# A change to a kernel

A Trainium2 kernel in raw Bass. Each change is traced through the code before it is run; then its result is given, and at the end why.

## The inputs

From the reference program:

~~~python
D_MODEL = 1024
BATCH = 1
SEQ = 256
DEPTH = 2
HEAD_DIM_ATTN = 64
N_HEADS_SB = 8
N_HEADS_DIL = 8
WIDTH_SB = N_HEADS_SB * HEAD_DIM_ATTN
WIDTH_DIL = N_HEADS_DIL * HEAD_DIM_ATTN
ATTN_WIDTH = WIDTH_SB + WIDTH_DIL
DIL_CONFIGS = ((128, 1), (512, 4), (2048, 16))
Q_BLOCK = 128
NUM_BUCKETS = 32
MAX_DISTANCE = 2048
N_HEADS_MLSTM = 8
HEAD_DIM_MLSTM = D_MODEL // N_HEADS_MLSTM
MLSTM_WIDTH = N_HEADS_MLSTM * HEAD_DIM_MLSTM
MLSTM_CHUNK = 128
CONV_WIDTH = 4
FORGET_BIAS_LO = 3.0
FORGET_BIAS_HI = 6.0
D_FF = 2816
N_EVEN = (DEPTH + 1) // 2
N_ODD = DEPTH // 2
EPS = 1e-6
N_EVEN_2 = (DEPTH + 1) // 2
N_ODD_2 = DEPTH // 2
HEAD_DIM = 64
NEG = -1e30
BIG = 1e30
NORM_EPS = 1e-6
N_BUCKETS = 32
MAX_DISTANCE_2 = 1024
N_BIAS_HEADS = 8
NSA_HEADS = 8
NSA_KV_HEADS = 2
NSA_GROUP = NSA_HEADS // NSA_KV_HEADS
CMP_LEN = 32
CMP_STRIDE = 16
CMP_HIDDEN = 256
SLC_BLOCK = 64
SLC_TOPN = 16
NSA_WINDOW = 512
NSA_QBLOCK = 128
MOBA_HEADS = 8
MOBA_BLOCK = 256
MOBA_TOPK = 3
MLA_HEADS = 4
def setup_inputs(seed=0):
    out = dict(first_inputs(seed))
    for name, value in second_inputs(seed + 1).items():
        if name != "x":
            out[name + "_2"] = value
    return out
def setup_inputs(seed=0):
    import zlib
    import numpy as np
    out = dict(_drawn_inputs(seed))
    spreads = {}
    factors = {'mlstm_head_g': 3.473,
     'rel_table_2': 3.129,
     'final_norm_2': 8.362,
     'norm_mix_2': 8.0,
     'norm_ffn_2': 3.498,
     'nsa_pos_k_2': 8.0,
     'nsa_pos_v_2': 8.0,
     'nsa_ck_w1_2': 4.53,
     'nsa_ck_w2_2': 5.074,
     'mla_q_norm_2': 8.0,
     'mla_kv_norm_2': 8.0,
     'mla_w_q_up_2': 3.111,
     'swa_sinks_2': 46.57}
    for name, (base, spread) in spreads.items():
        noise = np.random.default_rng([zlib.crc32(name.encode()), seed]).standard_normal(out[name].shape)
        drawn = base * np.exp(spread * noise) if base else spread * noise
        out[name] = jnp.asarray(drawn.astype(out[name].dtype))
    for name, factor in factors.items():
        out[name] = (out[name] * factor).astype(out[name].dtype)
    return out
~~~

## The kernel

This version passes the check below. Parts that the changes do not touch are left out, as marked.

~~~python
import math
from contextlib import ExitStack
import numpy as np
import concourse.bass as bass
from concourse import mybir
F32 = mybir.dt.float32
F32R = mybir.dt.float32r
ALU = mybir.AluOpType
ACT = mybir.ActivationFunctionType
AX = mybir.AxisListType
P = 128
T = 256
TT = T // P
D = 1024
KT = D // P
# ... lines 16 to 19 left out
E = 16
FE = 512
# ... lines 22 to 27 left out
PARTS = 4
GAINBUFS = 4
# ... lines 30 to 32 left out
WINDOWS = 5
SLOTS_ALL = WINDOWS * P
BLOCKS = 20
# ... lines 36 to 57 left out
    for at, mask in ((C_MSTRICT, j > p), (C_MINCL, j >= p)):
# ... lines 59 to 91 left out
def build(nc, I, out):
    ctx = ExitStack()
    with ctx:
        def sb(name, shape, dt=F32):
            return ctx.enter_context(nc.sbuf_tensor(name, shape, dt))
        def sem(name):
            return ctx.enter_context(nc.semaphore(name))
# ... lines 99 to 118 left out
        hh = [sb(f"hh{i}", [P, 2, T], F32R) for i in range(2)]
        hl = [sb(f"hl{i}", [P, 2, T], F32R) for i in range(2)]
# ... lines 121 to 123 left out
        rw_high = sb("router_high", [P, P], F32R)
        rw_low = sb("router_low", [P, P], F32R)
        stat = sb("stat", [P, 8])
        order = sb("group_order", [P, 4], mybir.dt.int32)
        psum = ctx.enter_context(nc.psum_tensor("psum", [P, 8, 512], F32))
# ... lines 129 to 138 left out
        piece_used = sem("piece_used")
# ... lines 140 to 172 left out
        tile_done = sem("token_tile_done")
# ... lines 174 to 186 left out
        route_pe, route_act, route_dve = trio("router")
# ... lines 188 to 192 left out
        gathered, gather_high, gather_low = sem("gathered"), sem("gather_high"), sem("gather_low")
        moe_gated, moe_hidden, moe_turned = sem("moe_gated"), sem("moe_hidden"), sem("moe_turned")
# ... lines 195 to 200 stand in the diff
        def slot(n, shape):
            k, w = shape
# ... lines 203 to 222 left out
        GU, DN, GUM = (KT, 256), (2, D), (KT // 2, FE)
# ... lines 224 to 229 left out
        def parts(n, shape):
            k, w = shape
            return [b[:, 0:k * w].rearrange("p (k w) -> p k w", k=k) for b in (wh[n % PARTS], low[n % RING])]
# ... lines 233 to 238 left out
        def moe_index(which, q, half):
            if which == "d":
                return 4 + 6 * q + 4 + half if q < E - 1 else 6 * E - 2 + half
            return (0 if q == 0 else 4 + 6 * (q - 1)) + (2 if which == "u" else 0) + half
# ... lines 243 to 247 left out
        def block_of(q, w):
            return 5 * (q // 4) + w
        def before(q, w):
            b = block_of(q, w)
            return b - 5 if w == 1 else b - 2 if w == 2 else b - 1
# ... lines 253 to 284 left out
        def t2(at, scale=1.0):
# ... lines 286 to 315 left out
        PROJ_AT, at = {}, 0
# ... lines 317 to 319 left out
        def pair_heads(qat, kat):
            def parts(h):
                p0 = 64 * (h % 2)
                return [(big[p0:p0 + 64, qat + (h // 2) * T:qat + (h // 2 + 1) * T],
                         big[p0:p0 + 64, kat + (h // 2) * T:kat + (h // 2 + 1) * T])]
            return parts
        def group_heads(qat, kat):
            def parts(h):
                p0, g = 64 * (h // 4), h % 4
                return [(big[p0:p0 + 64, qat + g * T:qat + (g + 1) * T], big[p0:p0 + 64, kat:kat + T])]
# ... lines 330 to 334 left out
        def soft(parts, v, heads, dv, dst, bias=True, scale=1.0, pad=None, gate=None):
# ... lines 336 to 348 left out
        at, steps = 0, 0
# ... lines 350 to 352 left out
        STAGES = []
# ... lines 354 to 421 left out
        ada_w = [big[:, SLOT * i:SLOT * (i + 1)].rearrange("p (k n) -> p k n", k=KT) for i in range(2)]
        ada_sum = [big[:, 2 * SLOT + D * i:2 * SLOT + D * (i + 1)] for i in range(2)]
        ada_bias = aux[0:1, 0:D]
        ADA_TURNS = {0: [(0, 0)], 1: [(0, 3)], 2: [(1, 0)], 3: [(1, 3)]}
# ... lines 426 to 432 stand in the diff
            if not JOINED[s]:
                eng.drain().then_inc(crossed, 1)
                eng.wait_ge(crossed, CROSSED[s])
        block = ctx.enter_context(nc.Block())
        @block.sync
        def _(sp):
            def load(n, src, shape):
                if n >= RING:
                    sp.wait_ge(piece_used, n - RING + 1)
                sp.dma_start(slot(n, shape), src).then_inc(loaded[n % RING], 16)
# ... lines 443 to 453 left out
            sp.dma_start(x[:, :, :], I["x"][0].rearrange("(t p) d -> p t d", p=P)).then_inc(x_in, 16)
            sp.dma_start(const[:, :], I["const"]).then_inc(const_in, 16)
            for kind, what, more in stream:
# ... lines 457 to 459 left out
                elif kind == "ffn":
                    chunked(n, lambda which, c: ffn_chunk(which, *what, c), more)
# ... lines 462 to 469 stand in the diff
        @block.gpsimd
        def _(pool):
# ... lines 472 to 487 left out
            def adaln(layer, first):
# ... lines 489 to 502 left out
                for j in range(rounds):
                    turn, r = j // 4, j % 4
                    q, total = q0 + turn, ada_sum[turn % 2]
# ... lines 506 to 515 left out
                    if r == 3:
                        pool.wait_ge(ada_bias_in, 16 * (q + 1))
                        step(17 * q + 17, total[0:1, :], total[0:1, :], ada_bias, ALU.add)
                        pool.dma_start(modpart[layer][first + turn], total).then_inc(ada_out, 16)
# ... lines 520 to 573 left out
        PIECE0, n_piece, extra = [], 0, iter(())
# ... lines 575 to 594 left out
        def early_lows(s):
            return 1 if STAGES[s - 1][0] == "turn" else len(early(s))
        def ran(s, *names):
            return sum(n in names for n, _, _ in STAGES[:s])
# ... lines 599 to 604 stand in the diff
            return sum(n == "residual" and a[0] == "gate" for n, a, _ in STAGES[:s])
        GAIN0 = [sum(u for _, _, u in STAGES[:s]) for s in range(len(STAGES))]
# ... lines 607 to 609 left out
        def wait_gain(eng, g):
            eng.wait_ge(gain_in[g % GAINBUFS], 16 * (g // GAINBUFS + 1))
        GB, UB = 4, 6
        route = aux
        GA, UA, YA = (4, 0), (5, 1), (6, 2)
# ... lines 615 to 618 left out
        bias_cols = biasT[:, :, :].rearrange("p h w -> p (h w)")
        y_sum = [bias_cols[:, D * w:D * (w + 1)] if w < 3 else wide[:, :, :, :].rearrange("p a h w -> p (a h w)")
# ... lines 621 to 627 stand in the diff
            if part == 1:
                return x23, 2, 2, (2, 3, 6, 7), 2
# ... lines 630 to 646 left out
        def _(pe):
            def mm(out_, lhsT, rhs, start, stop, **kw):
                return pe.matmul(out_, lhsT, rhs, start=start, stop=stop, **kw)
            def piece_in(n):
                pe.wait_ge(loaded[n % RING], slot_count(n))
            def used(last, n):
                last.then_inc(piece_used, 1)
                pe.wait_ge(piece_used, n + 1)
                pe.nop().then_inc(split, 1)
            def split_in(n):
                pe.wait_ge(split, n + 1)
            def three(out_, stationary, moving, first, last):
                (sh, sl), (mh, ml) = stationary, moving
                mm(out_, sh, mh, first, False)
                mm(out_, sh, ml, False, False)
                return mm(out_, sl, mh, False, last)
            def both(ap, *index):
                return [a[index] for a in ap]
            xs = (xh, xl)
# ... lines 666 to 692 left out
            def ffn(s, k, chunks):
                n0 = PIECE0[s]
# ... lines 695 to 757 left out
            def outproj(s, k):
# ... lines 759 to 803 left out
            def soft_attention(s, k, name):
                a = SOFT[name]
                h0, s0, n, dv = a["head0"], a["step0"], a["steps"], a["dv"]
                def scores(h):
# ... lines 808 to 811 left out
                    parts = a["parts"](h)
# ... lines 813 to 891 left out
            def residual(s, k, kind, coef):
# ... lines 893 to 951 left out
            def latent(s, k):
# ... lines 953 to 978 left out
                for h in range(MH):
                    for t in range(TT):
                        at = (h % 2) * T + t * P
                        pe.transpose(psum[:, 2 + h // 2, at:at + P], qm[:, t, h, 0:P], ident)
                        pe.transpose(psum[:, 4 + h // 2, at:at + P], vmla[:, t, h, 0:P], ident)
                        last = pe.transpose(psum[0:64, 6 + h // 2, at:at + P], qm[:, t, h, P:P + 64], ident)
                for t in range(TT):
# ... lines 986 to 996 stand in the diff
                pe.wait_ge(route_dve, k + 1)
                chosen = route[:, 592:600].rearrange("p (t g) -> p t g", t=TT)
# ... lines 999 to 1003 left out
                mm(psum[:, 5, 8:12], ones, chosen[:, 1], False, True).then_inc(route_pe, 1)
            def gather(k, part):
# ... lines 1006 to 1009 left out
                for j, bank in enumerate(banks):
                    if part == 1:
                        pe.wait_ge(gather_low, gather_count(k, 0, j))
                    elif part == 2:
                        pe.wait_ge(moe_gated, BLOCKS * k + 2)
                    for i in range(per):
                        kt, w = per * j + i, width * P
# ... lines 1017 to 1022 left out
            def weights_of_slots(k):
                for w in range(WINDOWS):
                    for t in range(TT):
                        last = mm(psum[:, 5, 16 + 4 * w:20 + 4 * w], onehot[:, t, w, :].bitcast(F32),
                                  route[:, R_LOC + 4 * t:R_LOC + 4 * t + 4], t == 0, t == TT - 1)
                last.then_inc(slot_weights, 1)
            def moe(s, k, layer):
                n0, b0 = PIECE0[s], BLOCKS * k
                def gate_up(q):
                    for which, banks in (("g", GA), ("u", UA)):
                        for half in range(2):
                            n = n0 + moe_index(which, q, half)
                            split_in(n)
                            piece = parts(n, GUM)
                            for w in windows_of(q):
                                if half == 0 and which == "g":
# ... lines 1039 to 1042 left out
                                    if before(q, w) >= 0:
                                        pe.wait_ge(moe_gated, b0 + before(q, w) + 1)
                                if half == 0 and which == "u":
                                    if q == 0:
                                        pe.wait_ge(slot_weights_out, k + 1)
                                    if before(q, w) >= 0:
                                        pe.wait_ge(moe_low, b0 + before(q, w) + 1)
                                for i in range(KT // 2):
                                    kt = i + half * KT // 2
# ... lines 1052 to 1057 stand in the diff
                        split_in(n)
                        piece = parts(n, DN)
                        for w in windows_of(q):
                            if half == 0:
                                pe.wait_ge(moe_low, b0 + block_of(q, w) + 1)
                                if before(q, w) >= 0:
                                    pe.wait_ge(moe_added, b0 + before(q, w) + 1)
                            h = [a[w == 1][:, :, :].rearrange("p f t -> p (f t)") for a in (hh, hl)]
                            for i in range(2):
                                f = 2 * half + i
                                for side in range(2):
                                    last = three(psum[:, YA[w == 1] + side, :],
                                                 both(h, slice(0, P), slice(f * P, (f + 1) * P)),
                                                 both(piece, slice(0, P), i, slice(side * 512, (side + 1) * 512)),
                                                 f == 0, f == 3)
                        last.then_inc(piece_used, 1)
                def turn_hidden(q):
                    for w in windows_of(q):
                        pe.wait_ge(moe_hidden, b0 + block_of(q, w) + 1)
                        h = hT[w == 1][:, :, :].rearrange("p f t -> p (f t)")
                        for f in range(4):
                            last = pe.transpose(psum[:, UA[w == 1], f * P:(f + 1) * P], h[:, f * P:(f + 1) * P], ident)
                        last.then_inc(moe_turned, 1)
                def turn_slots():
                    pe.wait_ge(moe_gated, b0 + 2)
                    pe.wait_ge(moe_low, b0 + 2)
                    pe.wait_ge(moe_added, b0 + 2)
                    for w in range(WINDOWS):
                        for t in range(TT):
                            at = T * w + P * t
# ... lines 1088 to 1095 stand in the diff
                    for t in range(TT):
                        for side in range(2):
# ... lines 1098 to 1108 stand in the diff
                    gate_up(q)
                    if q == 0:
# ... lines 1111 to 1117 left out
                    if q == E - 2:
                        give_back(0)
# ... lines 1120 to 1128 stand in the diff
                   "router": router}
            pe.wait_ge(const_in, 16)
            for s, (name, args, _) in enumerate(STAGES):
# ... lines 1132 to 1135 left out
        def _(act):
            steps = [0]
            def link(ins):
                steps[0] += 1
                ins.then_inc(act_step, 1)
                act.wait_ge(act_step, steps[0])
            def high_part(n, shape):
                act.wait_ge(loaded[n % RING], slot_count(n))
                if n >= PARTS:
                    act.wait_ge(piece_used, n - PARTS + 1)
                w = shape[0] * shape[1]
                act.activation(wh[n % PARTS][:, 0:w], ring[n % RING][:, 0:w], ACT.Copy).then_inc(high, 1)
# ... lines 1148 to 1157 left out
            def norm(s, k, m):
                if s == 0:
                    act.wait_ge(x_in, 16)
                for t in range(TT):
                    if JOINED[s]:
                        act.wait_ge(x_added, 2 * ran(s, "residual") - 2 + t + 1)
# ... lines 1164 to 1167 left out
            def turn(s, k):
                for q in range(4):
                    f = 4 * (q % 2)
                    act.wait_ge(turned, 4 * k + q + 1)
                    act.activation(xh[:, f:f + 4, (q // 2) * P:(q // 2 + 1) * P],
                                   psum[:, q, :].rearrange("p (a b) -> p a b", a=4), ACT.Copy).then_inc(turn_high, 1)
            def ffn(s, k, chunks):
                n0 = PIECE0[s]
# ... lines 1176 to 1179 left out
                def silu_of_gate(c):
                    act.wait_ge(piece_used, chunk_piece(n0, "g", c, chunks) + 1)
# ... lines 1182 to 1185 left out
                for c in range(chunks):
# ... lines 1187 to 1189 left out
                    silu_of_gate(c)
                    high_of("d", c)
                    if k == 0 and c == 1:
                        exp_of_pads()
            def moe(s, k, layer):
                n0, b0 = PIECE0[s], BLOCKS * k
                order_ = moe_order()
                def high_of(m):
                    if m < len(order_):
                        high_part(n0 + m, DN if order_[m][1] == "d" else GUM)
                def gather_copies(part):
# ... lines 1201 to 1206 left out
                def silu_of(q):
                    act.wait_ge(piece_used, n0 + moe_index("g", q, 1) + 1)
                    for w in windows_of(q):
                        if before(q, w) >= 0:
                            act.wait_ge(moe_turned, b0 + before(q, w) + 1)
                        act.activation(hT[w == 1][:, :, :].rearrange("p f t -> p (f t)"), psum[:, GA[w == 1], :],
                                       ACT.Silu).then_inc(moe_gated, 1)
                def hidden_high(q):
                    for w in windows_of(q):
                        act.wait_ge(moe_turned, b0 + block_of(q, w) + 1)
                        if q >= 1:
                            act.wait_ge(piece_used, n0 + moe_index("d", q - 1, 1) + 1)
                        act.activation(hh[w == 1][:, :, :].rearrange("p f t -> p (f t)"), psum[:, UA[w == 1], :],
                                       ACT.Copy).then_inc(moe_high, 1)
                def keep_slots():
                    act.wait_ge(slots_turned, k + 1)
                    for at, n in ((0, 512), (512, 512), (1024, 256)):
                        ins = act.activation(nrmr[:, at:at + n], psum[:, at // 512, 0:n], ACT.Copy)
                    ins.then_inc(slots_kept, 1)
                def outputs_high(w):
                    act.wait_ge(moe_added, b0 + 15 + w + 1)
                    if w >= 2:
                        act.wait_ge(returned, WINDOWS * k + w - 1)
                    act.activation(y_h[w % 2], y_sum[w], ACT.Copy).then_inc(y_high, 1)
                gather_copies(0)
                for m in range(PARTS):
                    high_of(m)
                for m, which, q, half in order_:
# ... lines 1235 to 1246 left out
                    if which == "d" and half == 1 and q + 1 < E:
                        hidden_high(q + 1)
# ... lines 1249 to 1255 stand in the diff
                for j, pieces in enumerate(PROJ[name]):
                    if j + 2 < len(widths):
                        high_part(PIECE0[s] + j + 2, (KT, widths[j + 2]))
                    act.wait_ge(piece_used, PIECE0[s] + j + 1)
# ... lines 1260 to 1278 left out
            def outproj(s, k):
                for j in range(len(early(s)), 4):
                    high_part(PIECE0[s] + j, GU)
            def residual(s, k, kind, coef):
# ... lines 1283 to 1288 left out
                else:
                    act.wait_ge(spread_pe, SPREAD0[s] + 1)
                    act.activation(gain[GAIN0[s] % GAINBUFS][:, :], psum[:, 4:6, :].rearrange("p b w -> p (b w)"),
                                   ACT.Copy).then_inc(gate_copied, 1)
# ... lines 1293 to 1334 left out
            def mlstm(s, k):
                def outputs(h):
                    act.wait_ge(ml_pe, 3 * h + 5 if h < H - 1 else 3 * H)
                    act.activation(raw[:, :, h, :], psum[:, 4 + h % 2, 0:2 * VW].rearrange("p (t w) -> p t w", t=TT),
                                   ACT.Copy).then_inc(ml_act, 1)
# ... lines 1340 to 1350 left out
            def compress(s, k):
                act.wait_ge(piece_used, PIECE0[s] + 4)
                act.activation(big[0:30, N_U:N_U + 512].rearrange("p (a b) -> p a b", a=2), psum[0:30, 1:3, 0:256],
                               ACT.Gelu_apprx_tanh).then_inc(comp_act, 1)
            def cmp_attention(s, k):
                act.activation(gview(S_G), gview(S_G), ACT.Sigmoid).then_inc(cmp_act, 1)
# ... lines 1357 to 1361 left out
            def latent(s, k):
# ... lines 1363 to 1371 left out
                act.wait_ge(piece_used, n + 1)
# ... lines 1373 to 1377 left out
                act.wait_ge(piece_used, n + 2)
# ... lines 1379 to 1384 left out
                act.activation(big[:, O_QNT:O_QNT + 1024], psum[:, 2:4, :].rearrange("p b w -> p (b w)"), ACT.Copy)
                act.activation(big[:, O_KNT:O_KNT + 1024], psum[:, 4:6, :].rearrange("p b w -> p (b w)"), ACT.Copy)
# ... lines 1387 to 1394 stand in the diff
            ones = const[:, C_ONES:C_ONES + 1]
            fns = {"setup": setup, "norm": norm, "turn": turn, "ffn": ffn, "moe": moe, "project": project,
                   "outproj": outproj, "residual": residual, "stick": stick, "soft": soft_attention, "gates": gates,
# ... lines 1398 to 1409 left out
        def _(dve):
            steps = [0]
            def link(ins):
                steps[0] += 1
                ins.then_inc(dve_step, 1)
                dve.wait_ge(dve_step, steps[0])
            def mark(ins, signal, value):
                ins.then_inc(signal, 1)
                dve.wait_ge(signal, value)
            def tt(out_, a, b, op):
                return dve.tensor_tensor(out_, a, b, op)
            def setup(s, k):
# ... lines 1422 to 1441 left out
                for i in range(2):
                    tt(pad_a[i], pad_m[i][:, 0:512], pad_m[i][:, 1:513], ALU.subtract)
                    ins = tt(pad_e[i], pad_b[i], pad_m[i][:, 1:513], ALU.subtract)
                ins.then_inc(setup_dve, 1)
            def scan_pads():
                dve.wait_ge(setup_act, 2)
                for i in range(2):
                    ins = dve.tensor_tensor_scan(pad_b[i], pad_a[i], pad_e[i], float(i), ALU.mult, ALU.add)
# ... lines 1450 to 1459 left out
            def norm(s, k, m):
# ... lines 1461 to 1463 left out
                for t in range(TT):
                    dve.wait_ge(squared, SQ0[s] + t + 1)
                    link(dve.reciprocal(stat[:, t:t + 1], stat[:, t:t + 1]))
                    ins = dve.scalar_tensor_tensor(out=nrm[:, t, :], in0=x[:, t, :], scalar=stat[:, t:t + 1],
# ... lines 1468 to 1490 left out
            def low_part(s, n, shape):
                dve.wait_ge(high, SPLIT0[s] + n - PIECE0[s] + 1)
# ... lines 1493 to 1495 left out
            def outproj(s, k):
# ... lines 1497 to 1502 left out
            def ffn(s, k, chunks):
                n0 = PIECE0[s]
# ... lines 1505 to 1508 left out
                def hidden_features(c):
# ... lines 1510 to 1512 left out
                    dve.wait_ge(piece_used, chunk_piece(n0, "u", c, chunks) + 1)
                    tt(h, h, up, ALU.mult).then_inc(hidden, 1)
                    dve.wait_ge(hidden, v + 1)
                    if c >= 2:
                        dve.wait_ge(piece_used, chunk_piece(n0, "d", c - 2, chunks) + 1)
                    dve.tensor_copy(hh[c % 2][:, :, :], h).then_inc(hidden, 1)
                    dve.wait_ge(hidden, v + 2)
                    tt(hl[c % 2][:, :, :], h, hh[c % 2][:, :, :].bitcast(F32), ALU.subtract).then_inc(hidden, 1)
                def low_of(which, c):
                    low_part(s, chunk_piece(n0, which, c, chunks), DN if which == "d" else GU)
                for c in range(chunks):
                    if c + 1 < chunks:
                        low_of("g", c + 1)
                        low_of("u", c + 1)
                    hidden_features(c)
                    low_of("d", c)
                    if k == 0 and c == 2:
                        scan_pads()
            def moe(s, k, layer):
                n0, b0 = PIECE0[s], BLOCKS * k
                order_ = moe_order()
                weight = route[:, R_SLOTW:R_SLOTW + 4 * WINDOWS]
                def low_of(m):
                    if m < len(order_):
                        low_part(s, n0 + m, DN if order_[m][1] == "d" else GUM)
                def gather_rests(part):
                    (hi, lo), _, width, banks, per = gather_parts(part)
                    for j, bank in enumerate(banks):
                        dve.wait_ge(gather_high, gather_count(k, part, j))
                        to = slice(per * j, per * (j + 1))
                        tt(lo[:, to, :], psum[:, bank, :].rearrange("p (k t) -> p k t", k=per),
                           hi[:, to, :].bitcast(F32), ALU.subtract).then_inc(gather_low, 1)
                def weighted_hidden(q):
                    dve.wait_ge(piece_used, n0 + moe_index("u", q, 1) + 1)
                    for w in windows_of(q):
                        i = 4 * w + q // 4
                        h = hT[w == 1][:, :, :].rearrange("p f t -> p (f t)")
                        dve.wait_ge(moe_gated, b0 + block_of(q, w) + 1)
                        dve.scalar_tensor_tensor(out=h, in0=h, scalar=weight[:, i:i + 1], in1=psum[:, UA[w == 1], :],
                                                 op0=ALU.mult, op1=ALU.mult).then_inc(moe_hidden, 1)
                def hidden_low(q):
                    for w in windows_of(q):
                        hi, lo = (a[w == 1][:, :, :].rearrange("p f t -> p (f t)") for a in (hh, hl))
                        dve.wait_ge(moe_high, b0 + block_of(q, w) + 1)
                        tt(lo, psum[:, UA[w == 1], :], hi.bitcast(F32), ALU.subtract).then_inc(moe_low, 1)
                def add_outputs(q):
                    dve.wait_ge(piece_used, n0 + moe_index("d", q, 1) + 1)
                    for w in windows_of(q):
                        b = YA[w == 1]
                        y = psum[:, b:b + 2, :].rearrange("p b n -> p (b n)")
                        if q < 4:
                            dve.tensor_copy(y_sum[w], y).then_inc(moe_added, 1)
                        else:
# ... lines 1566 to 1577 stand in the diff
                        weighted_hidden(q)
                    low_of(m + PARTS)
# ... lines 1580 to 1583 left out
                    if q == E - 2 and which == "u" and half == 1:
                        outputs_low(0)
                        outputs_low(1)
                    if q == E - 1 and which == "u" and half == 1:
                        outputs_low(2)
# ... lines 1589 to 1597 stand in the diff
                if kind == "norm":
                    wait_gain(dve, g)
                else:
                    dve.wait_ge(gate_copied, k_gate(s) + 1)
                for t in range(TT):
                    y = psum[:, 2 * t:2 * t + 2, :].rearrange("p b w -> p (b w)")
                    wait_tile(dve, s, t)
                    if kind == "norm":
                        dve.wait_ge(squared, SQ0[s] + t + 1)
                        link(dve.reciprocal(stat[:, t:t + 1], stat[:, t:t + 1]))
                        ins = dve.scalar_tensor_tensor(out=nrm[:, t, :], in0=y, scalar=stat[:, t:t + 1],
                                                       in1=factor, op0=ALU.mult, op1=ALU.mult)
                    else:
                        ins = tt(nrm[:, t, :], y, factor, ALU.mult)
# ... lines 1612 to 1615 left out
                    if kind == "norm":
                        ins = dve.scalar_tensor_tensor(out=x[:, t, :], in0=nrm[:, t, :], scalar=coef,
                                                       in1=x[:, t, :], op0=ALU.mult, op1=ALU.add)
                    else:
                        ins = tt(x[:, t, :], x[:, t, :], nrm[:, t, :], ALU.add)
                    ins.then_inc(x_added, 1)
# ... lines 1622 to 1660 left out
            def soft_attention(s, k, name):
# ... lines 1662 to 1683 left out
                if a["pad"] is not None:
                    m, total = (small[:, c:c + 16].rearrange("p (t h) -> p h t", t=TT) for c in (a["pad"], a["pad"] + 16))
# ... lines 1686 to 1740 left out
            def mlstm(s, k):
# ... lines 1742 to 1779 left out
                for t in range(TT):
                    ins = tt(nrm[:, t, :], nrm[:, t, :], gain[g % GAINBUFS][:, :], ALU.mult)
# ... lines 1782 to 1804 left out
            def cmp_attention(s, k):
# ... lines 1806 to 1820 left out
                for t in range(TT):
                    ins = tt(cS[:, :, t, :], cS[:, :, t, :], spread(mx[:, :, t], 2, 16), ALU.subtract)
# ... lines 1823 to 1847 left out
            def latent(s, k):
# ... lines 1849 to 1851 left out
                for t in range(TT):
# ... lines 1853 to 1855 left out
                    ins = dve.scalar_tensor_tensor(out=ckv, in0=ckv, scalar=stat[:, 2 + t:3 + t], in1=aux[:, 256:384],
                                                   op0=ALU.mult, op1=ALU.mult)
                ins.then_inc(lat_dve, 1)
# ... lines 1859 to 1866 left out
                for t in range(TT):
                    tmp = [hT[t][:, i // 2, P * (i % 2):P * (i % 2) + P].rearrange("p (h w) -> p h w", h=MH)
                           for i in range(4)]
                    ins = rope(qm[:, t, :, P:P + 64], t, tmp)
                ins.then_inc(lat_dve, 1)
# ... lines 1872 to 1874 left out
            def router(s, k):
# ... lines 1876 to 1880 left out
                aff, biased_ = at(0, 8, 4), at(64, 8, 4)
                gt, eq = at(128, 8, 4, 4), at(256, 8, 4, 4)
                sel, top, rank = at(384, 8, 4), at(448, 8, 4), at(512, 8, 4)
                group, grank = at(576, 2, 4), at(592, 2, 4)
                ggt, geq = at(608, 2, 4, 4), at(640, 2, 4, 4)
                total = at(672, 2)
                lower = const[:, C_LOWER:C_LOWER + 16].rearrange("p (a b) -> p a b", a=4)
                for t in range(TT):
# ... lines 1889 to 1898 stand in the diff
                        tt(g_[:, :, j, :], values, other, ALU.is_gt)
                        last = tt(e_[:, :, j, :], values, other, ALU.is_equal)
# ... lines 1901 to 1905 left out
                link(dve.tensor_scalar(sel, rank, 1.5, None, ALU.is_lt))
                link(tt(top, sel, biased_, ALU.mult))
                link(dve.tensor_reduce(group.rearrange("p a b -> p (a b)"), top, AX.X, ALU.add))
# ... lines 1909 to 1915 stand in the diff
                link(tt(w, w, spread(total, 2, E), ALU.mult))
                for t in range(TT):
                    ins = dve.tensor_reduce(route[:, R_LOC + 4 * t:R_LOC + 4 * t + 4],
# ... lines 1919 to 1921 left out
            def place_slots(k, at, ranks, chosen):
                counted = at(688, 3, 4)
                position, pgt, peq = at(704, 1, 4), at(712, 1, 4, 4), at(728, 1, 4, 4)
                first, more, mine = at(764, 4), at(768, 4), at(772, 2, 4)
# ... lines 1926 to 1932 stand in the diff
                link(tt(found, spread(place, 1, 4), spread(iota[:, 0:4], 2, 4), ALU.is_equal))
                link(tt(found, found, spread(iota[:, 0:4], 1, 4), ALU.mult))
                link(dve.tensor_reduce(groups, found, AX.X, ALU.add))
                dve.tensor_copy(order[:, :], groups).then_inc(order_set, 1)
# ... lines 1937 to 1976 left out
~~~

## The check

Each version is built for the chip and then run in the instruction-level simulator with its race detector on. The run must end, and the outputs must be finite and agree with the reference within bounds. A version can fail by a data race, a semaphore race, a deadlock, NaN or inf, wrong values, a read of memory that it has not written, or a refusal by the build. The simulator fills memory that was never written with NaN and refuses most reads of bytes that still belong to an earlier tile.

## Change 1, to the kernel above

~~~diff
--- before.py
+++ after.py
@@ -195,6 +195,8 @@
         moe_high, moe_low, moe_added = sem("moe_hidden_high"), sem("moe_hidden_low"), sem("moe_added")
         slots_turned, slots_kept = sem("slots_turned"), sem("slots_kept")
         y_high, y_low, returned = sem("y_high"), sem("y_low"), sem("y_returned")
+        half_down, half_added = sem("last_half_down"), sem("last_half_added")
+        half_high, half_low = sem("last_half_high"), sem("last_half_low")
         ident = const[:, C_IDENT:C_IDENT + P]
         def cols(w, c0, n):
             return w[:, c0:c0 + n].rearrange("(k p) n -> p k n", p=P)
@@ -426,7 +428,8 @@
         JOINED = [s > 0 and (name, STAGES[s - 1][0]) in (("norm", "residual"), ("final", "residual"),
                                                          ("turn", "norm"), ("soft", "soft"), ("moe", "router"),
                                                          ("ffn", "setup"),
-                                                         ("residual", "ffn"), ("residual", "outproj"))
+                                                         ("residual", "ffn"), ("residual", "outproj"),
+                                                         ("residual", "moe"))
                   for s, (name, _, _) in enumerate(STAGES)] + [False]
         CROSSED = [3 * (s - sum(JOINED[1:s + 1])) for s in range(len(STAGES) + 1)]
         def boundary(eng, s):
@@ -462,8 +465,10 @@
                     n += 3 * more
                 else:
                     sp.wait_ge(order_set, what + 1)
-                    group = [sp.value_load(order[0:1, g:g + 1], min_val=0, max_val=3) for g in range(4)]
+                    group = []
                     for m, which, q, half in moe_order():
+                        if q == len(group) < 4:
+                            group.append(sp.value_load(order[0:1, q:q + 1], min_val=0, max_val=3))
                         load(n + m, moe_piece(which, what, half, group[q % 4] * 4 + q // 4),
                              DN if which == "d" else GUM)
                     n += 6 * E
@@ -599,6 +604,8 @@
         def wait_tile(eng, s, t):
             if t == 0:
                 eng.wait_ge(tile_done, ran(s, "residual") + 1)
+            elif STAGES[s - 1][0] == "moe":
+                eng.wait_ge(returned, WINDOWS * ran(s, "moe"))
             else:
                 eng.wait_ge(piece_used, PIECE0[s])
         def k_gate(s):
@@ -621,7 +628,7 @@
                  [:, 4096 + D * (w - 3):4096 + D * (w - 2)] for w in range(WINDOWS)]
         y_h, y_l = ([t[:, :, :].rearrange("p k t -> p (k t)")[:, D * i:D * (i + 1)] for i in range(2)] for t in (xh, xl))
         back = [nrmr[:, T * w:T * (w + 1)] for w in range(WINDOWS)]
-        R_LOC, R_SLOTW = 800, 808
+        R_LOC, R_SLOTW, R_AFF = 800, 808, 900
         def gather_parts(part):
             if part == 0:
                 return (xh, xl), 0, 2, (2, 3, 6, 7), 2
@@ -986,11 +993,14 @@
                     last = pe.transpose(psum[0:64, 0, t * P:(t + 1) * P], big_n(O_KR, 64)[:, t, :], ident)
                 last.then_inc(lat_pe, 1)
             def router(s, k):
-                for t in range(TT):
-                    for kt in range(KT):
-                        last = three(psum[:, 0, E * t:E * t + E], both(xs, slice(0, P), kt, slice(t * P, (t + 1) * P)),
-                                     both((rw_high, rw_low), slice(0, P), slice(E * kt, E * kt + E)),
-                                     kt == 0, kt == KT - 1)
+                for kt in range(KT):
+                    last = three(psum[0:E, 0, 0:T], both((rw_high, rw_low), slice(0, P), slice(E * kt, E * kt + E)),
+                                 both(xs, slice(0, P), kt, slice(0, T)), kt == 0, kt == KT - 1)
+                last.then_inc(route_pe, 1)
+                pe.wait_ge(route_act, k + 1)
+                for t in range(TT):
+                    last = pe.transpose(psum[:, 1, E * t:E * t + E], route[0:E, R_AFF + t * P:R_AFF + (t + 1) * P],
+                                        ident[0:E, 0:E])
                 last.then_inc(route_pe, 1)
                 count_groups(k)
             def count_groups(k):
@@ -1052,6 +1062,22 @@
                                     last = three(psum[:, banks[w == 1], :], window_x(w, kt),
                                                  both(piece, slice(0, P), i, slice(0, FE)), kt == 0, kt == KT - 1)
                             last.then_inc(piece_used, 1)
+                def last_down():
+                    q, w = E - 1, WINDOWS - 1
+                    n, h = n0 + moe_index("d", q, 0), [a[0][:, :, :].rearrange("p f t -> p (f t)") for a in (hh, hl)]
+                    pe.wait_ge(moe_low, b0 + BLOCKS)
+                    pe.wait_ge(moe_added, b0 + BLOCKS - 1)
+                    for side in range(2):
+                        for f in range(4):
+                            if side == 0:
+                                split_in(n + f // 2)
+                            last = three(psum[:, YA[0] + side, :], both(h, slice(0, P), slice(f * P, (f + 1) * P)),
+                                         both(parts(n + f // 2, DN), slice(0, P), f % 2,
+                                              slice(side * 512, (side + 1) * 512)), f == 0, f == 3)
+                            if side == 1 and f % 2:
+                                last.then_inc(piece_used, 1)
+                        if side == 0:
+                            last.then_inc(half_down, 1)
                 def down(q):
                     for half in range(2):
                         n = n0 + moe_index("d", q, half)
@@ -1088,8 +1114,18 @@
                             last = pe.transpose(psum[:, at // 512, at % 512:at % 512 + P],
                                                 onehot[:, t, w, :].bitcast(F32), ident)
                     last.then_inc(slots_turned, 1)
+                def give_back_last():
+                    w = WINDOWS - 1
+                    for side in range(2):
+                        pe.wait_ge(half_low, 2 * k + side + 1)
+                        for t in range(TT):
+                            for i, y in enumerate((y_h, y_l)):
+                                last = mm(psum[:, 2 * t + side, :], back[w][:, t * P:(t + 1) * P],
+                                          y[w % 2][:, side * 512:(side + 1) * 512], False, i == 1)
+                            if side == 1:
+                                last.then_inc(tile_done if t == 0 else returned, 1)
                 def give_back(w):
-                    pe.wait_ge(y_low, WINDOWS * k + w + 1)
+                    pe.wait_ge(y_low, (WINDOWS - 1) * k + w + 1)
                     if w == 0:
                         pe.wait_ge(slots_kept, k + 1)
                         pe.wait_ge(moe_added, b0 + 17)
@@ -1098,11 +1134,8 @@
                             for i, y in enumerate((y_h, y_l)):
                                 last = mm(psum[:, 2 * t + side, :], back[w][:, t * P:(t + 1) * P],
                                           y[w % 2][:, side * 512:(side + 1) * 512],
-                                          w == 0 and i == 0, w == WINDOWS - 1 and i == 1)
+                                          w == 0 and i == 0, False)
                     last.then_inc(returned, 1)
-                    if w == WINDOWS - 1:
-                        pe.wait_ge(returned, WINDOWS * (k + 1))
-                        pe.nop().then_inc(tile_done, 1)
                 gather(k, 0)
                 weights_of_slots(k)
                 for q in range(E):
@@ -1120,9 +1153,9 @@
                         give_back(1)
                     if q == E - 1:
                         give_back(2)
-                down(E - 1)
+                last_down()
                 give_back(3)
-                give_back(4)
+                give_back_last()
             fns = {"setup": setup, "turn": turn, "ffn": ffn, "moe": moe, "project": project, "outproj": outproj,
                    "stick": stick, "soft": soft_attention, "gates": gates, "mlstm": mlstm, "norm": norm,
                    "residual": residual, "compress": compress, "cmp": cmp_attention, "latent": latent,
@@ -1249,7 +1282,11 @@
                         if q + 1 == 2:
                             keep_slots()
                 outputs_high(3)
-                outputs_high(4)
+                act.wait_ge(returned, WINDOWS * k + 3)
+                for side in range(2):
+                    at = slice(512 * side, 512 * side + 512)
+                    act.wait_ge(half_added, 2 * k + side + 1)
+                    act.activation(y_h[0][:, at], y_sum[WINDOWS - 1][:, at], ACT.Copy).then_inc(half_high, 1)
             def project(s, k, name):
                 widths = WIDTHS[name]
                 act.wait_ge(ada_out, 16 * {"attn": 3, "mlstm": 9}.get(name, 12))
@@ -1387,8 +1424,8 @@
             def router(s, k):
                 for t in range(TT):
                     act.activation(rows_h[:, t, :], nrm[:, t, :], ACT.Copy).then_inc(rows_high, 1)
-                act.wait_ge(route_pe, 2 * k + 1)
-                act.activation(route[:, 0:2 * E], psum[:, 0, 0:2 * E], ACT.Sigmoid).then_inc(route_act, 1)
+                act.wait_ge(route_pe, 3 * k + 1)
+                act.activation(route[0:E, R_AFF:R_AFF + T], psum[0:E, 0, 0:T], ACT.Sigmoid).then_inc(route_act, 1)
                 act.activation(stat[:, 7:8], const[:, C_EPS:C_EPS + 1], ACT.Silu)
             def final(s, k):
                 norm(s, k, None)
@@ -1566,12 +1603,13 @@
                             dve.wait_ge(moe_added, b0 + block_of(q - 4, w) + 1)
                             tt(y_sum[w], y_sum[w], y, ALU.add).then_inc(moe_added, 1)
                 def outputs_low(w):
-                    dve.wait_ge(y_high, WINDOWS * k + w + 1)
+                    dve.wait_ge(y_high, (WINDOWS - 1) * k + w + 1)
                     tt(y_l[w % 2], y_sum[w], y_h[w % 2].bitcast(F32), ALU.subtract).then_inc(y_low, 1)
                 gather_rests(0)
+                low_of(0)
                 dve.wait_ge(slot_weights, k + 1)
                 mark(dve.tensor_copy(weight, psum[:, 5, 16:16 + 4 * WINDOWS]), slot_weights_out, k + 1)
-                for m in range(PARTS):
+                for m in range(1, PARTS):
                     low_of(m)
                 for m, which, q, half in order_:
                     if which == "u" and half == 1:
@@ -1589,9 +1627,21 @@
                     if which == "d" and half == 1:
                         if q + 1 < E:
                             hidden_low(q + 1)
-                        add_outputs(q)
-                outputs_low(3)
-                outputs_low(4)
+                            add_outputs(q)
+                    if which == "d" and half == 1 and q == E - 2:
+                        outputs_low(3)
+                total, w = y_sum[WINDOWS - 1], WINDOWS - 1
+                dve.wait_ge(moe_added, b0 + block_of(E - 5, w) + 1)
+                for side in range(2):
+                    at = slice(512 * side, 512 * side + 512)
+                    if side == 0:
+                        dve.wait_ge(half_down, k + 1)
+                    else:
+                        dve.wait_ge(piece_used, n0 + 6 * E)
+                    tt(total[:, at], total[:, at], psum[:, YA[0] + side, :], ALU.add).then_inc(half_added, 1)
+                    dve.wait_ge(half_high, 2 * k + side + 1)
+                    ins = tt(y_l[0][:, at], total[:, at], y_h[0][:, at].bitcast(F32), ALU.subtract)
+                    ins.then_inc(half_low, 1)
             def residual(s, k, kind, coef):
                 g = GAIN0[s]
                 factor = gain[g % GAINBUFS][:, :]
@@ -1889,10 +1939,11 @@
                     dve.wait_ge(rows_high, 2 * k + t + 1)
                     tt(rows_l[:, t, :], nrm[:, t, :], rows_h[:, t, :].bitcast(F32), ALU.subtract)\
                         .then_inc(rows_low, 1)
-                dve.wait_ge(route_act, k + 1)
+                dve.wait_ge(route_pe, 3 * k + 2)
+                affinity = psum[:, 1, 0:2 * E].rearrange("p (a b) -> p a b", b=4)
                 rb = small[:, S_RB:S_RB + E].rearrange("p (g e) -> p g e", g=4)
                 for t in range(TT):
-                    link(tt(biased_[:, 4 * t:4 * t + 4], aff[:, 4 * t:4 * t + 4], rb, ALU.add))
+                    link(tt(biased_[:, 4 * t:4 * t + 4], affinity[:, 4 * t:4 * t + 4], rb, ALU.add))
                 def ranks(values, n, g_, e_, out_):
                     for j in range(4):
                         other = spread(values[:, :, j], 2, 4)
@@ -1909,7 +1960,7 @@
                 ranks(group, 2, ggt, geq, grank)
                 mark(dve.tensor_scalar(grank, grank, 0.5, None, ALU.is_lt), route_dve, k + 1)
                 link(tt(sel, sel, spread(grank.rearrange("p a b -> p (a b)"), 2, 4), ALU.mult))
-                link(tt(aff, aff, sel, ALU.mult))
+                link(tt(aff, affinity, sel, ALU.mult))
                 link(dve.tensor_reduce(total, route[:, 0:32].rearrange("p (t e) -> p t e", t=TT), AX.X, ALU.add))
                 link(dve.reciprocal(total, total))
                 w = route[:, 0:32].rearrange("p (t e) -> p t e", t=TT)
@@ -1926,7 +1977,7 @@
                 seat, seats = at(780, 2), at(784, 2, 5)
                 found, groups = at(832, 4, 4), at(848, 4)
                 iota = const[:, C_IOTA:C_IOTA + P]
-                dve.wait_ge(route_pe, 2 * k + 2)
+                dve.wait_ge(route_pe, 3 * k + 3)
                 link(dve.tensor_copy(route[:, 688:700], psum[:, 5, 0:12]))
                 ranks(counted[:, 2:3, :], 1, pgt, peq, position)
                 place = position[:, 0, :]
~~~

### Trace

1. Hunks in order.
 - Semaphores half_down, half_added, half_high, half_low are added.
 - ("residual","moe") joins JOINED, so that boundary's drain goes.
 - SP loads the group registers lazily.
 - wait_tile gets a moe branch on returned.
 - R_AFF = 900 is added in route.
 - The PE router swaps operands, writes psum[0:16, 0, 0:256] and transposes back into bank 1; route_pe rises three times per router.
 - last_down and give_back_last are added; y_high and y_low drop to 4 per moe; stop flags change.
 - ACT and DVE do window 4 in halves; low_of(0) moves up; outputs_low(3) moves into the loop.
 - DVE reads affinities from bank 1.

2. Registers: is `group[q % 4]` ever read early? moe_index puts g(0) at 0-1, u(0) at 2-3, g(1) at 4-5, u(1) at 6-7, d(0) at 8-9. At the first piece q=0 and len=0, so it loads. At m=4, q=1 and len=1, so it loads. At d(0) q=0, len=2, and group[0] exists. g(3) at 16 loads the fourth; d(15) uses group[3]. `order_set` was awaited before the loop.

3. Router product: lhsT is [128,16], rhs [128,256], output 16 partitions by 256 fp32 = 1 KiB, inside one bank. First matmul starts at kt=0 and the last stops at kt=7. route_pe becomes 3k+1. ACT waits 3k+1 and writes route[0:16, 900:1156]; PE waits `route_act, k + 1`, then transposes [16,128] with ident[0:16,0:16] into psum[:, 1, 16t:16t+16], 16 columns per tile. route_pe becomes 3k+2; count_groups makes 3k+3, which place_slots awaits. Counts agree.

4. Does 900:1156 collide? Printed uses of route reach found at 832:848, groups from 848, R_SLOTW 808:828. None of these touches 900. The width of aux is in a left-out line; ada_bias shows at least 1024, so 1156 columns is not confirmed.

5. Affinity operands: `tt(biased_, affinity, rb)` has one PSUM input, and `tt(aff, affinity, sel)` has one too. The Trainium skill's PSUM page says a second PSUM tensor input reads zeros; that case does not arise. While DVE reads bank 1, PE writes bank 5 for counts. Bank 1 is next written by gate_up of window 1 (UA), behind the gather that needs the DVE's later slots. Sigmoid before transpose keeps order 16t+e, matching `b=4` groups.

6. low_of(0) before `slot_weights`: it needs high for piece 0. ACT does gather_copies(0), then high_of(0), neither of which needs DVE's slot weights. gather_rests(0) still precedes. No cycle.

7. Window 3 early. Blocks: q=14 holds window 3 (block 18), q=15 window 4 (block 19), by block_of and before. u(15) is m=90,91, d(14) is 92,93, d(15) is 94,95. low_of(m+4) at 90,91 already splits 94,95 before DVE reaches m=93. There DVE does hidden_low(15), add_outputs(14) making moe_added 19, then outputs_low(3), waiting y_high 4k+4. ACT's outputs_high(3) needs moe_added b0+19 and returned 5k+2. give_back(1) supplies the latter and comes before last_down. Can ACT be stuck before outputs_high(3)? After hidden_high(15) the printed lines leave it no DVE work. Closed on the printed lines.

8. last_down waits moe_low b0+20 and moe_added b0+19. Side 0 fills bank 6 with f=0..3, start at f=0, stop at f=3, using both pieces after split_in. It raises half_down once. Side 1 fills bank 7, and piece_used rises at f=1 and f=3: two increments, reaching n0+96 = `n0 + 6 * E`. DVE reads bank 6 while PE writes bank 7: different banks, no collision.

9. DVE tail, side 0: total half is added, half_added 2k+1; ACT copies into y_h[0], half_high 2k+1; DVE subtracts, half_low 2k+1. Side 1 gives 2k+2. The read of total after its own write is ordered through half_added and half_high, so the Vector page's stale same-engine read does not occur. y_h[0] and y_l[0] were last read by give_back(2); ACT's `returned, 5k+3` covers both, DVE through half_high.

10. give_back_last: banks 2t+side, start False onto sums begun at w=0. Side 0 touches banks 0 and 2. Side 1 touches bank 1, raising tile_done, then bank 3, raising returned to 5k+5. Tile 0 (banks 0,1) is complete at tile_done; the tensor page says matmuls complete in order. wait_tile t=1 waits 5·ran = 5. tile_done still rises once per residual.

11. Without the boundary, residual may write nrm[:, 0, :] while PE still reads back[4] = nrmr[:, 1024:1280]. If nrmr shares bytes with nrm, these are tile 1's columns; tile 0 occupies 0:1024, read only through back[0..3], all ended before tile_done. Tile 1 waits for returned. ACT's residual scratch is in left-out lines.

12. moe_added: block 19 no longer increments it, so one moe leaves 19. Does anyone need 20? outputs_high(4) is gone; last_down wants b0+19. For k=0 the total suffices. For k=1, b0=20, and last_down would want 39 with only 38 delivered: a hang. How many moe stages exist? STAGES is left out. `ffn(s, k, chunks)` takes its chunk count as an argument, while D_FF=2816 alone would fix one (11 chunks of 256); a second dense width, if there is one, would suggest one of the two later layers is dense and one is moe. S_RB carries no k. Against that, router and moe carry k throughout and moe takes `layer`. Undecided by printed lines, leaning to one.

13. y_high and y_low are 4 per moe and all waits use `(WINDOWS - 1) * k`. returned remains 5. Those counts hold for any k.

14. Weighing: the sole fault found is conditional, a hang at a second moe stage, which a dense ffn of another width would speak against. The riskiest new access otherwise is residual's tile 0 beside give_back_last, closed by tile_done on the bank 1 matmul and `returned` for tile 1. A pass is expected, with the deadlock as the main alternative.

Verdict before the run: it passes the check (chance of passing: 70 in 100).

### Result

The version deadlocked.

~~~text
DeadlockException: Deadlock detected!
simulate(): machine quiescent with 48 timeline(s) still parked — deadlock:
  core 0 I-14272: parked on SemWait { wait: SyncWait { sync_type: semaphore, id: 187, ant_name: Some("moe_added"), wait_mode: sem_ge_imm, wait_value: Some(23), wait_reg: None }, receive_overhead_ns: 29 }
  core 0 I-142
~~~

## Trying a fix

Step 12 found this fault. The one complete entry, `moe_added` at 23, is `b0 + 2 + 1` with `b0 = 20`: a second moe inherits 19, so three additions make only 22. Later entries are cut. Block 19's second half must raise `moe_added` again.

~~~diff
--- before.py
+++ after.py
@@ -1286,5 +1286,8 @@
                 for side in range(2):
                     at = slice(512 * side, 512 * side + 512)
-                    act.wait_ge(half_added, 2 * k + side + 1)
+                    if side == 0:
+                        act.wait_ge(half_added, k + 1)
+                    else:
+                        act.wait_ge(moe_added, b0 + BLOCKS)
                     act.activation(y_h[0][:, at], y_sum[WINDOWS - 1][:, at], ACT.Copy).then_inc(half_high, 1)
             def project(s, k, name):
@@ -1639,5 +1642,6 @@
                     else:
                         dve.wait_ge(piece_used, n0 + 6 * E)
-                    tt(total[:, at], total[:, at], psum[:, YA[0] + side, :], ALU.add).then_inc(half_added, 1)
+                    ins = tt(total[:, at], total[:, at], psum[:, YA[0] + side, :], ALU.add)
+                    ins.then_inc(half_added if side == 0 else moe_added, 1)
                     dve.wait_ge(half_high, 2 * k + side + 1)
                     ins = tt(y_l[0][:, at], total[:, at], y_h[0][:, at].bitcast(F32), ALU.subtract)
~~~

Each moe now raises `moe_added` 20 times and `half_added` once, matching `b0 = BLOCKS * k` and the new ACT waits. The twentieth increment follows `half_down` and the first `half_high`, hence the PE and ACT waits for `b0 + 19`, so no semaphore race should arise. The printed `y_high`, `y_low`, `returned` and `route_pe` counts fit a second moe. A fault hidden behind the hang, such as a later reuse of `aux`, remains the main risk; a pass is likelier. Chance of passing: 84 in 100.

The patched version passed the check.

The run confirms that a twentieth `moe_added` per stage ends the hang; it was not run on a chip. The patch cures the fault: ACT waits at the same addition as before, so no overlap is given up. "must raise `moe_added` again" is too strong, since waits counting 19 per stage would also do. That "three additions" precede the stall rests on `windows_of`, which is left out.

## Why change 1 failed

The deciding rule is the code's arithmetic: waits based on `b0 = BLOCKS * k` need `BLOCKS` increments from every earlier stage. Before the change `add_outputs` ran for the last expert too and raised `moe_added` for block 19, so base and total agreed. The Trainium skill's page on debugging hangs lists unsatisfiable semaphore waits as a cause, so a chip would hang too (not run).

The trace in hindsight. Step 12 found the fault and then let it go: "Undecided by printed lines, leaning to one." It leaned to a single `moe` stage from the dense feed-forward's chunk count and from `S_RB` carrying no k, neither of which fixes how many `moe` stages exist. The message shows a wait above 20, so there is a second.

The printed diff pointed there. The change rescales `y_high` and `y_low` to `(WINDOWS - 1) * k` and `route_pe` to `3 * k`, work that has an effect only when k reaches 1. Steps 3 and 13 checked those counts and did not set them beside `moe_added`, whose total fell without a new base.

Step 12 also placed the stall too late, at "39 with only 38 delivered": the second stage stops in its first round, so `last_down` is never reached there. Step 14 then forecast a pass over a definite count mismatch. Steps 7 and 8 had already accepted the `moe_added` waits of b0+19, which were met only at k=0 and hold again at k=1 in the patched version. Step 10's "5·ran = 5" is 10 at the second stage.

To carry over. When a change alters how often a stage raises a counter that runs on across repeated stages, recompute the per-stage total and check the base of every wait on it at k=1, starting from that stage's first waits. Other counters rescaled in the same diff are evidence that k reaches 1.
